# A change to a kernel

A Trainium2 kernel in raw Bass. Each change is traced through the code before it is run; then its result is given, and at the end why.

## The inputs

From the reference program:

~~~python
D_MODEL = 1024
BATCH = 1
SEQ = 256
DEPTH = 2
N_MIXERS = 2
N_HEADS = 16
HEAD_DIM = 64
NSA_KV_GROUPS = 4
NSA_Q_PER_GROUP = N_HEADS // NSA_KV_GROUPS
CMP_BLOCK = 32
CMP_STRIDE = 16
CMP_HIDDEN = 256
SEL_BLOCK = 64
SEL_TOPK = 16
SEL_Q_CHUNK = 64
WINDOW = 512
Q_BLOCK = 128
NUM_BUCKETS = 32
MAX_DISTANCE = 128
D_FF = 2816
RMS_EPS = 1e-6
NEG_INF = -1e30
FORCED_SCORE = 1e9
Q_DIM = N_HEADS * HEAD_DIM
KV_DIM = NSA_KV_GROUPS * HEAD_DIM
NSA_IN_DIM = Q_DIM + 6 * KV_DIM + 3 * N_HEADS
FOX_IN_DIM = 3 * Q_DIM + N_HEADS
N_NSA_LAYERS = (DEPTH + 1) // 2
N_FOX_LAYERS = DEPTH // 2
kernel_name = "nsa_fox_macaron_sandwich_hybrid"
_drawn_inputs = setup_inputs
def setup_inputs(seed: int = 0) -> dict:
    key = jax.random.key(seed)
    ks = jax.random.split(key, 16)
    nrm = lambda k, shape, fan_in: jax.random.normal(k, shape, jnp.float32) * (fan_in ** -0.5)
    dh = HEAD_DIM
    return {
        "x": jax.random.normal(ks[0], (BATCH, SEQ, D_MODEL), jnp.float32),
        "norm_g": 1.0 + 0.05 * jax.random.normal(ks[1], (DEPTH, 6, D_MODEL), jnp.float32),
        "ffn_w_gate": nrm(ks[2], (DEPTH, 2, D_MODEL, D_FF), D_MODEL),
        "ffn_w_up": nrm(ks[3], (DEPTH, 2, D_MODEL, D_FF), D_MODEL),
        "ffn_w_down": nrm(ks[4], (DEPTH, 2, D_FF, D_MODEL), D_FF),
        "rel_bias": 0.5 * jax.random.normal(ks[5], (NUM_BUCKETS, N_HEADS), jnp.float32),
        "nsa_w_in": nrm(ks[6], (N_NSA_LAYERS, D_MODEL, NSA_IN_DIM), D_MODEL),
        "nsa_cmp_pe": 0.1 * jax.random.normal(ks[7], (N_NSA_LAYERS, 2, CMP_BLOCK, dh), jnp.float32),
        "nsa_cmp_w1": nrm(ks[8], (N_NSA_LAYERS, 2, CMP_BLOCK * dh, CMP_HIDDEN), CMP_BLOCK * dh),
        "nsa_cmp_b1": 0.01 * jax.random.normal(ks[9], (N_NSA_LAYERS, 2, CMP_HIDDEN), jnp.float32),
        "nsa_cmp_w2": nrm(ks[10], (N_NSA_LAYERS, 2, CMP_HIDDEN, dh), CMP_HIDDEN),
        "nsa_w_out": nrm(ks[11], (N_NSA_LAYERS, Q_DIM, D_MODEL), Q_DIM),
        "fox_w_in": nrm(ks[12], (N_FOX_LAYERS, D_MODEL, FOX_IN_DIM), D_MODEL),
        "fox_b_f": 2.0 + 0.1 * jax.random.normal(ks[13], (N_FOX_LAYERS, N_HEADS), jnp.float32),
        "fox_w_out": nrm(ks[14], (N_FOX_LAYERS, Q_DIM, D_MODEL), Q_DIM),
    }
def setup_inputs(seed=0):
    import zlib
    import numpy as np
    out = dict(_drawn_inputs(seed))
    spreads = {}
    factors = {'nsa_cmp_b1': 6.62, 'fox_b_f': 30.544}
    for name, (base, spread) in spreads.items():
        noise = np.random.default_rng([zlib.crc32(name.encode()), seed]).standard_normal(out[name].shape)
        drawn = base * np.exp(spread * noise) if base else spread * noise
        out[name] = __import__('jax').numpy.asarray(drawn.astype(out[name].dtype))
    for name, factor in factors.items():
        out[name] = (out[name] * factor).astype(out[name].dtype)
    return out
~~~

## The kernel

This version passes the check below. Parts that the changes do not touch are left out, as marked.

~~~python
from contextlib import ExitStack
import numpy as np
import concourse.bass as bass
from concourse import mybir
F32 = mybir.dt.float32
F32R = mybir.dt.float32r
ALU = mybir.AluOpType
ACT = mybir.ActivationFunctionType
AX = mybir.AxisListType
P = 128
D = 1024
S = 256
KT = D // P
TT = S // P
FF = 2816
UC = 256
NCH = FF // UC
H = 16
DH = 64
G = 4
CB, CS = 32, 16
NC = (S - CB) // CS + 1
# ... lines 23 to 27 left out
RING = 4
# ... lines 29 to 81 left out
def trunk(nc, x, norm_g, w_gate, w_up, w_down, rel_bias, nsa_in, cmp_pe, cmp_w1, cmp_b1, cmp_w2,
          nsa_out, fox_in, fox_bf, fox_out, consts, onehots, out, scratch):
    with ExitStack() as ctx:
        def sb(name, shape, dt=F32):
            return ctx.enter_context(nc.sbuf_tensor(name, shape, dt))
# ... lines 87 to 89 left out
        raw = sb("raw", [P, RING, 2048])
        wlo = nc.alloc_sbuf_tensor_at("wlo", [P, RING, 2048], F32R, offset=ring_at)
        whi = sb("whi", [P, RING, 2048], F32R)
        res = sb("res", [P, TT, D])
        xhl = sb("xhl", [P, KT, 2, S], F32R)
        xhi, xlo = xhl[:, :, 0, :], xhl[:, :, 1, :]
# ... lines 96 to 118 left out
        pairsv = pairs[:, :].rearrange("p (g t) -> p g t", g=G)
        probc = pairs[:, :].rearrange("p (t h c) -> p t h c", t=TT, h=H)
        back = pairs[0:NB + 1, 0:SCORES]
# ... lines 122 to 134 stand in the diff
        vcmp = sb("vcmp", [P, G, DH])
# ... lines 136 to 167 left out
        ps = ctx.enter_context(nc.psum_tensor("ps", [P, 8, 512], F32))
        ident = cst[:, C_ID:C_ID + P]
        YB, GB, UB, OB, MB = 0, 4, 5, 6, 7
        PTB, NGB = YB + 2, YB + 2
        HB = MB
        CMB = [YB + 3, MB]
        raw_in = [sem(f"raw_in{i}") for i in range(RING)]
        early_in = [sem(f"early_in{i}") for i in range(5)]
        w_hi, w_lo, unit_done = sem("w_hi"), sem("w_lo"), sem("unit_done")
        res_in = [sem("res0_in"), sem("res1_in")]
        ident_in, part_hi = sem("ident_in"), sem("part_hi")
# ... lines 179 to 183 left out
        first_in, first_lo = [sem("first0_in"), sem("first1_in")], sem("first_lo")
# ... lines 185 to 190 left out
        xT_ready, xhi_ready, xlo_ready = sem("xT_ready"), sem("xhi_ready"), sem("xlo_ready")
# ... lines 192 to 196 left out
        proj_ready = sem("proj_ready")
# ... lines 198 to 201 left out
        kcmp_zero = sem("kcmp_zero")
        flat_ready, hid_mm, hid_ready, hidR_zero, hidR_ready = sem("flat_ready"), sem("hid_mm"), sem("hid_ready"), sem("hidR_zero"), sem("hidR_ready")
        cmp_mm, cmp_ready = sem("cmp_mm"), sem("cmp_ready")
        flat_pad, part_mm, part_ready = sem("flat_pad"), sem("part_mm"), sem("part_ready")
        sc_keys, sc_copied, sc_mm, sc_step, sc_logits, sc_exp = sem("sc_keys"), sem("sc_copied"), sem("sc_mm"), sem("sc_step"), sem("sc_logits"), sem("sc_exp")
        probc_zero, probc_ready, probcT_mm, probcT_ready = sem("probc_zero"), sem("probc_ready"), sem("probcT_mm"), sem("probcT_ready")
        scores_mm, logits_ready, exp_done = sem("scores_mm"), sem("logits_ready"), sem("exp_done")
        rsum_ready, fac_ready, prob_ready = sem("rsum_ready"), sem("fac_ready"), sem("prob_ready")
        probT_mm, probT_ready, heads_mm = sem("probT_mm"), sem("probT_ready"), sem("heads_mm")
# ... lines 211 to 214 left out
        STAGE0 = {"nsa": 0, "fox": H}
# ... lines 216 to 222 stand in the diff
            if s == NSUB - 1 and post:
# ... lines 224 to 339 left out
        def _(pool):
# ... lines 341 to 367 left out
            def scale_probs(n):
# ... lines 369 to 372 left out
                for a in range(2):
                    for t, (c0, c1) in enumerate(((0, P), (P, SCORES))):
                        p_ = prob[b][:, a, c0:c1]
                        c = H * (1 + n % 2) + 2 * (n // 2) + a
                        g_ = gate[:, t, c:c + 1] if n < H else 1.0
                        last = nc.gpsimd.tensor_scalar(p_, p_, fac[:, b, a, t:t + 1], g_, ALU.mult, ALU.mult)
# ... lines 379 to 386 stand in the diff
            load_gain(0, 1)
            load_gain(1, 0)
            for b in range(4):
                pool.wait_ge(unit_done, 9 + 2 * b)
                pool.dma_start(bias[:, 4 * b:4 * b + 4, :],
                               bass.AP(scratch.tensor, 4 * b * SCORES, [[1, P], [SCORES, 4], [1, S]])).then_inc(bias_in, 16)
            for b in range(4):
                pool.wait_ge(unit_done, 17 + 2 * b)
# ... lines 395 to 398 left out
            def pair_tokens(kv):
# ... lines 400 to 402 left out
                for a in range(2):
                    src = kcv[64 * a:64 * a + 64, kv, :, :]
                    pool.dma_start(pairsv[0:64, a:G:2, :], src).then_inc(pairs_in[kv], 16)
                    pool.dma_start(pairsv[64:128, a:G:2, 0:S - 1], src[:, :, 1:S]).then_inc(pairs_in[kv], 16)
            nc.gpsimd.memset(kcmp[:, :, :, :], 0.0).then_inc(kcmp_zero, 1)
            pool.wait_ge(glo_ready, 1)
            nc.gpsimd.memset(flatv[:, :, G * NC:64], 0.0).then_inc(flat_pad, 1)
            pair_tokens(0)
# ... lines 411 to 417 stand in the diff
            nc.gpsimd.memset(pairs[:, :], 0.0).then_inc(probc_zero, 1)
            for r in range(2):
                pool.wait_ge(unit_done, U0[1] + 7 + r)
                load_w1(1, 2 + r)
                pool.wait_ge(proj_ready, 7 + r)
                for a in range(2):
# ... lines 424 to 429 stand in the diff
                if s + 1 < NSUB:
                    load_gain(s + 1, 0)
                if KINDS[s] == "fox":
                    pool.wait_ge(cum_ready, 1)
                    pool.dma_start(scratch[:, 0:S], cum[0:H, :]).then_inc(cum_out, 16)
                    pool.wait_ge(cum_out, 16)
                    pool.dma_start(bias[:, :, :], bass.AP(scratch.tensor, 0, [[0, P], [SCORES, H], [1, S]])).then_inc(decay_in, 16)
# ... lines 437 to 440 left out
        def _(act):
# ... lines 442 to 449 left out
            def hi_part(u, b):
                cols = slice(1024 * b, 1024 * b + 1024)
                if u < 2:
                    act.wait_ge(raw_in[u] if b else first_in[u], 16)
                elif b == 0:
                    raw_here(u)
                nc.scalar.activation(whi[:, u % RING, cols], raw_of(u)[:, cols], ACT.Copy).then_inc(w_hi if b else part_hi, 1)
# ... lines 457 to 477 left out
            def split_x(s, t):
                for b in range(2):
                    i = 4 * s + 2 * t + b
                    act.wait_ge(xT_ready, i + 1)
                    src = ps[:, YB + 2 * t + b, :].rearrange("p (k n) -> p k n", k=4)
                    nc.scalar.activation(xhi[:, 4 * b:4 * b + 4, t * P:(t + 1) * P], src, ACT.Copy).then_inc(xhi_ready, 1)
# ... lines 484 to 543 left out
            def exps(kind, n):
                b = n % PB
                act.wait_ge(logits_ready, n + 1)
                for a in range(2):
                    for t, (c0, c1) in enumerate(((0, P), (P, SCORES))):
                        p_ = prob[b][:, a, c0:c1]
# ... lines 550 to 568 stand in the diff
                group_hi(N // 2 - 1)
# ... lines 570 to 572 left out
            square_x(0)
# ... lines 574 to 580 stand in the diff
            for s, kind in enumerate(KINDS):
# ... lines 582 to 584 left out
                else:
                    nproj = 10 if kind == "nsa" else 12
                    def evacuate(k):
                        act.wait_ge(unit_done, u0 + k + 1)
# ... lines 589 to 604 left out
                    def scores_out(r):
                        act.wait_ge(sc_keys, r + 1)
                        if r:
                            act.wait_ge(sc_mm, 1)
                        nc.scalar.activation(scoresT, ps[:, OB if r else YB + 2, 0:S], ACT.Copy).then_inc(sc_copied, 1)
                    def compressed_exp(r):
                        act.wait_ge(sc_logits, r + 1)
                        v = sc[:, :, 8 * r:8 * r + 8, :]
                        nc.scalar.activation(v, v, ACT.Exp).then_inc(sc_exp, 1)
                    def gelu(kv):
                        act.wait_ge(hid_mm, kv + 1)
# ... lines 616 to 619 left out
                    for k in range(1, nproj - 1 if kind == "nsa" else nproj):
                        evacuate(k - 1)
                        if k > 1:
# ... lines 623 to 628 stand in the diff
                        if kind == "nsa" and k == 5:
# ... lines 630 to 636 left out
                            nc.scalar.activation(fT[:, 3, :], fT[:, 2, :], ACT.Ln, bias=1.0).then_inc(f_ln, 1)
# ... lines 638 to 649 stand in the diff
                    square(s, 1, 0, b)
# ... lines 651 to 669 left out
        def _(dve):
            def lo(u):
                if u < NUNITS:
                    dve.wait_ge(w_hi, u + 1)
                    nc.vector.tensor_tensor(wlo[:, u % RING, :], raw_of(u), whi[:, u % RING, :].bitcast(F32), ALU.subtract).then_inc(w_lo, 1)
# ... lines 675 to 724 left out
            def split_x(s, t):
                for b in range(2):
                    dve.wait_ge(xhi_ready, 4 * s + 2 * t + b + 1)
                    src = ps[:, YB + 2 * t + b, :].rearrange("p (k n) -> p k n", k=4)
                    at = (slice(None), slice(4 * b, 4 * b + 4), slice(t * P, (t + 1) * P))
                    nc.vector.tensor_tensor(xlo[at], src, xhi[at].bitcast(F32), ALU.subtract).then_inc(xlo_ready, 1)
# ... lines 731 to 812 left out
            def factors(kind, n):
# ... lines 814 to 846 stand in the diff
                        if j < G_:
# ... lines 848 to 856 stand in the diff
            nc.vector.memset(ones_row[:, :], 1.0).then_inc(ones_set, 1)
            norm_input(0, 0)
# ... lines 859 to 868 stand in the diff
                    ffn(s)
                else:
                    nproj = 10 if kind == "nsa" else 12
                    def gather(kv):
                        dve.wait_ge(pairs_in[kv], 64)
                        if kv:
                            dve.wait_ge(part_mm, 1)
# ... lines 876 to 881 left out
                    def heads_part(v, r):
                        return v[:, :, 8 * r:8 * r + 8]
# ... lines 884 to 887 left out
                    def compressed_logits(r):
                        dve.wait_ge(sc_mm, r + 1)
                        dve.wait_ge(bias_in, 64)
                        hs = slice(8 * r, 8 * r + 8)
                        s_ = ps[:, OB if r else YB + 2, S:2 * S].rearrange("p (t h c) -> p t h c", t=TT, c=CS)
                        nc.vector.tensor_tensor(sc[:, 0, hs, 0:c1], s_[:, 0, :, 0:c1], bias_at(hs, P + CB - 1, c1, CS), ALU.add)
                        nc.vector.tensor_scalar(sc[:, 0, hs, c1:NC], s_[:, 0, :, c1:NC], NEG, None, ALU.add)
                        nc.vector.tensor_tensor(sc[:, 1, hs, :], s_[:, 1, :, 0:NC], bias_at(hs, CB - 1, NC, CS), ALU.add).then_inc(sc_step, 1)
                    def compressed_max(r):
                        s_ = heads_part(sc, r)
                        dve.wait_ge(sc_step, 5 * r + 1)
# ... lines 899 to 911 stand in the diff
                                                                  gate[:, t, hs], ALU.mult, ALU.mult)
                        last.then_inc(sc_step, 1)
# ... lines 914 to 920 stand in the diff
                            src = hid[:, m, :]
# ... lines 922 to 938 stand in the diff
                        dve.wait_ge(cross_ready, crossed(kind, k))
                        scale = DH ** -0.5 if is_query(kind, k) else 1.0
                        bank, c_ = bank_of(kind, k), cross_sb(kind, k)
                        m_ = main_of(bank)
                        if kind == "nsa":
                            dst = [kcv[:, 0], kcv[:, 1], qT[:, 0:2, :], qT[:, 2:4, :], kN[:, 0], kN[:, 1], qT[:, 4:6, :], qT[:, 6:8, :]][k - 2]
                            nc.vector.scalar_tensor_tensor(dst, m_, scale, c_, ALU.mult, ALU.add).then_inc(proj_ready, 1)
# ... lines 946 to 954 left out
                    for k in range(1, nproj - 1 if kind == "nsa" else nproj):
# ... lines 956 to 963 left out
                        if kind == "fox" and k >= 9:
# ... lines 965 to 972 stand in the diff
                            if k == 4:
# ... lines 974 to 977 left out
                            if k == 6:
# ... lines 979 to 991 stand in the diff
                        elif k == 3:
# ... lines 993 to 997 left out
                        elif k in (8, 9, 10):
                            r = 0 if k == 8 else 1
                            hs = slice(KT * r, KT * r + KT)
                            if k < 10:
                                dve.wait_ge(decay_in, 16)
                                masked(near[r], bias[:, hs, 0:P])
                            if k != 9:
# ... lines 1005 to 1016 stand in the diff
                for b in range(2):
# ... lines 1018 to 1034 left out
        def _(pe):
            def mm(out_, l, r, start, stop):
                return nc.tensor.matmul(out_, l, r, start=start, stop=stop)
# ... lines 1038 to 1042 left out
            def wcols(slot):
                return [w[:, slot, :].rearrange("p (k n) -> p k n", k=KT) for w in (whi, wlo)]
# ... lines 1045 to 1056 left out
            def tokens(u, slot, bank, tiles=(0, 1), x_parts=None, before={}):
                pe.wait_ge(w_lo, u + 1)
                wh, wl = wcols(slot)
                for t in tiles:
                    for k in range(KT):
                        if k in before:
                            before[k]()
                        if x_parts is not None and k in (0, 4):
                            pe.wait_ge(xlo_ready, x_parts + 1 + k // 4)
                        last = split_mm(ps[:, bank, t * UC:(t + 1) * UC], (xhi[:, k, t * P:(t + 1) * P], xlo[:, k, t * P:(t + 1) * P]),
                                        (wh[:, k, :], wl[:, k, :]), k == 0, k == KT - 1)
                if TT - 1 in tiles:
                    last.then_inc(unit_done, 1)
            def twin_features(u, bank, between=None):
# ... lines 1071 to 1085 stand in the diff
                tile = slice(t * P, (t + 1) * P)
                n = 0
# ... lines 1088 to 1130 left out
            def first_tokens():
                wh, wl = wcols(0)
                o_ = ps[:, GB, 0:UC]
                def products(v, w, b, signal, count):
                    pe.wait_ge(signal, count)
                    for k in range(4 * b, 4 * b + 4):
# ... lines 1137 to 1146 stand in the diff
                wh, wl = wcols(1)
                o_ = ps[:, UB, 0:UC]
                for b in range(2):
                    pe.wait_ge(w_hi if b else part_hi, 2)
                    for k in range(4 * b, 4 * b + 4):
# ... lines 1152 to 1157 stand in the diff
            def row_products(slot, left, k, t, first=False, final=False):
                wh, wl = wrows(slot)
# ... lines 1160 to 1163 left out
            def rows(u, slot, left, first):
                pe.wait_ge(w_lo, u + 1)
# ... lines 1166 to 1213 left out
            def hold_clock(n):
                for _ in range(n):
                    mm(ps[:, GB, 0:P], ident, ident, True, True)
            def open_sublayer(s, product_T=None):
                u0 = U0[s]
                T1 = [lambda: transpose_input(s, 1, (0,)), lambda: transpose_input(s, 1, (1,))]
                if s == 0:
                    pe.wait_ge(ones_set, 1)
                    pe.wait_ge(gain_row_in, 16)
                    for b in range(2):
                        last = mm(ps[:, OB + b, :], ones_row[:, :], gain_row[:, 512 * b:512 * b + 512], True, True)
                    last.then_inc(gain_mm, 1)
# ... lines 1226 to 1235 stand in the diff
                if KINDS[s] == "fox":
                    tokens_high(u0 + 2, OB, 0, True)
                    pair_low(u0, GB, 0)
# ... lines 1239 to 1301 left out
            def gates(bank, c0, c1):
                pe.wait_ge(glo_ready, 1)
                for k in range(KT):
# ... lines 1305 to 1311 stand in the diff
                    pe.wait_ge(proj_ready, PROJ0["nsa"] + 9)
# ... lines 1313 to 1318 stand in the diff
            def compress_fold(kv):
                pe.wait_ge(part_ready, kv + 1)
                for m in range(2):
                    last = mm(ps[:, CMB[kv], HID + m * 64:HID + m * 64 + G * NC], hid_part[:, m * P:(m + 1) * P], cst[:, C_FOLD:C_FOLD + G * NC], True, True)
                last.then_inc(hid_mm, 1)
            def compress_out(kv):
# ... lines 1325 to 1329 left out
                else:
                    pe.wait_ge(hidR_ready, 1)
                    for g in range(G):
                        for m in range(2):
# ... lines 1334 to 1340 stand in the diff
                    return slice(64 * (h % 2), 64 * (h % 2) + 64)
# ... lines 1342 to 1370 left out
                def turn(g, ready={}):
                    for b in range(3):
# ... lines 1373 to 1381 left out
                        last.then_inc(probT_mm, 1)
                def heads(n):
                    b = n % 2
                    pe.wait_ge(probT_ready, 3 * (n // 2) + 2 + b)
# ... lines 1386 to 1388 left out
                    c0 = (pair % (2 // per)) * S
                    final = kind == "fox" or n % 2 == 1
# ... lines 1391 to 1397 stand in the diff
                        if n in (0, 8):
                            pe.wait_ge(probcT_ready, n // 8 + 1)
                        for a in range(2):
                            compressed_head(a)
                    for a in range(2):
                        mm(ps[side(a), HB, c0:c0 + S], values(n, a, 0), probT[:, b, a, 0:S], kind == "fox", False)
# ... lines 1404 to 1418 stand in the diff
                    elif j == G_:
                        pe.wait_ge(logits_ready, n0 + N)
                        out_rows(0, 0)
# ... lines 1422 to 1431 left out
            for s, kind in enumerate(KINDS):
# ... lines 1433 to 1439 left out
                def project(k, between=None):
                    if kind == "nsa" or k > 4:
                        pe.wait_ge(proj_ready, pr0 + k - 1)
                    if by_token(kind, k):
                        tokens(u0 + k, (u0 + k) % RING, bank_of(kind, k))
                    else:
                        twin_features(u0 + k, bank_of(kind, k), between)
# ... lines 1447 to 1463 left out
                if kind == "nsa":
                    def compressed_scores(r):
                        for pair in range(4 * r, 4 * r + 4):
                            c0 = 32 * (pair - 4 * r)
                            last = mm(ps[c0:c0 + 32, OB if r else YB + 2, 0:S], kcmp[:, 2 * pair // G, :, :].rearrange("p a c -> p (a c)"),
                                      qT[:, pair, :], True, True)
                        last.then_inc(sc_keys, 1)
                    def turn_scores(r):
                        pe.wait_ge(sc_copied, r + 1)
# ... lines 1473 to 1483 stand in the diff
                            for t in range(TT):
                                c0 = (g % 2) * S + t * P
                                last = nc.tensor.transpose(ps[:, OB, c0:c0 + P], probc[:, t, G * g:G * g + G, :].rearrange("p h c -> p (h c)"), ident)
                        last.then_inc(probcT_mm, 1)
                    for k in range(3, 9):
# ... lines 1489 to 1498 left out
                        if k == 6:
                            compress_out(0)
# ... lines 1501 to 1518 stand in the diff
        "nsa_cmp_w1", "nsa_cmp_b1", "nsa_cmp_w2", "nsa_w_out", "fox_w_in", "fox_b_f", "fox_w_out"]
# ... lines 1520 to 1534 left out
~~~

## The check

Each version is built for the chip and then run in the instruction-level simulator with its race detector on. The run must end, and the outputs must be finite and agree with the reference within bounds. A version can fail by a data race, a semaphore race, a deadlock, NaN or inf, wrong values, a read of memory that it has not written, or a refusal by the build. The simulator fills memory that was never written with NaN and refuses most reads of bytes that still belong to an earlier tile.

## Change 1, to the kernel above

~~~diff
--- before.py
+++ after.py
@@ -122,13 +122,14 @@
         flat = sb("flat", [P, 1024])
         flatv = flat[:, :].rearrange("p (k n) -> p k n", k=16)
         gw = flat[:, 0:KT * GWC].rearrange("p (k n) -> p k n", k=KT)
-        probcT = flat[:, :].rearrange("p (g t) -> p g t", g=G)
+        probcT_first = sb("probcT_first", [P, 2 * S])
+        probcT = [v[:, c:c + S] for v, c in ((probcT_first, 0), (probcT_first, S), (flat, 2 * S), (flat, 3 * S))]
         ghi = sb("ghi", [P, KT, GWC], F32R)
         glo = sb("glo", [P, KT, GWC], F32R)
         late = sb("late", [P, 4 * SCORES + TT * H * NC + 2 * G * NC])
         probT_buf = late[:, 0:4 * SCORES]
         probT = probT_buf.rearrange("p (b a n) -> p b a n", b=2, a=2)
-        hidR = late[:, 0:1024].rearrange("p (m g r c) -> p m g r c", m=2, g=G, r=4)
+        hidR = flat[:, :].rearrange("p (m g r c) -> p m g r c", m=2, g=G, r=4)
         sc = late[:, 4 * SCORES:4 * SCORES + TT * H * NC].rearrange("p (t h c) -> p t h c", t=TT, h=H)
         hid = late[:, 4 * SCORES + TT * H * NC:4 * SCORES + TT * H * NC + 2 * G * NC].rearrange("p (m n) -> p m n", m=2)
         kcmp = sb("kcmp", [P, G, 2, CS])
@@ -216,7 +217,6 @@
         PAIR0 = {"nsa": 0, "fox": 8}
         PROJ0 = {"nsa": 0, "fox": 10}
         STAGES = {"nsa": H, "fox": H // 2}
-        EARLY_STAGES = {"nsa": 0, "fox": 3}
         def norm_index(s, post, t):
             if s == 0 and not post:
                 return t
@@ -379,8 +379,11 @@
                 last.then_inc(prob_ready, 1)
             nc.gpsimd.memset(half[:, :], -0.5).then_inc(half_set, 1)
             pool.wait_ge(half_set, 1)
-            for t in range(TT):
-                rstd_of(0, 0, t)
+            rstd_of(0, 0, 0)
+            pool.wait_ge(first_in[1], 16)
+            pool.wait_ge(part_hi, 1)
+            nc.gpsimd.tensor_copy(whi[:, 1, 0:1024], raw[:, 1, 0:1024]).then_inc(part_hi, 1)
+            rstd_of(0, 0, 1)
             pool.wait_ge(pre_evac, 1)
             pool.dma_start(scratch, vec[:, :]).then_inc(vec_out, 16)
             pool.wait_ge(vec_out, 16)
@@ -411,7 +414,6 @@
             pair_tokens(1)
             pool.wait_ge(part_mm, 1)
             load_w1(1, 0)
-            nc.gpsimd.memset(probT_buf[:, 0:1024], 0.0).then_inc(hidR_zero, 1)
             pool.wait_ge(unit_done, U0[1] + 6)
             load_w1(1, 1)
             pool.wait_ge(flat_ready, 2)
@@ -424,6 +426,9 @@
                     pool.dma_start(kX[64 * (1 - a):64 * (1 - a) + 64, r, :, :], kN[64 * a:64 * a + 64, r, :, :]).then_inc(kx_in[r], 16)
             for n in range(H):
                 scale_probs(n)
+                if n == 1:
+                    pool.wait_ge(part_mm, 2)
+                    nc.gpsimd.memset(flat[:, :], 0.0).then_inc(hidR_zero, 1)
             between_sublayers(1)
             for s in range(2, NSUB):
                 load_gain(s, 1)
@@ -550,19 +555,17 @@
                         last = nc.scalar.activation(p_, p_, ACT.Exp, bias=nmax[:, b, a, t:t + 1], scale=-1.0,
                                                     accum_out=ssum[:, b, a, t:t + 1])
                 last.then_inc(exp_done, 1)
-            def attend(kind, out_unit, after_exps):
+            def attend(kind, out_unit):
                 n0, p0, N = STAGE0[kind], PAIR0[kind], STAGES[kind]
                 per = 2 if kind == "nsa" else 1
                 def group_hi(g):
                     act.wait_ge(heads_mm, n0 + 2 * g + 2)
                     k, m = 2 * g // per, 2 // per
                     nc.scalar.activation(xhi[:, k:k + m, :], ps[:, HB, 0:m * S].rearrange("p (k n) -> p k n", k=m), ACT.Copy).then_inc(ohi_ready, m)
-                for i in range(EARLY_STAGES[kind], N):
+                for i in range(4, N):
                     if i > 4 and i % 2 == 1:
                         group_hi(i // 2 - 2)
                     exps(kind, n0 + i)
-                    if i in after_exps:
-                        after_exps[i]()
                 hi(out_unit)
                 group_hi(N // 2 - 2)
                 hi(out_unit + 1)
@@ -574,7 +577,6 @@
             for b in range(2):
                 hi_part(0, b)
             split_x(0, 0)
-            hi_part(1, 0)
             square_x(1)
             hi_part(1, 1)
             split_x(0, 1)
@@ -623,6 +625,8 @@
                             hi(u0 + k + 2)
                         if kind == "fox" and k >= 9:
                             exps(kind, H + k - 9)
+                        if kind == "fox" and k == 11:
+                            exps(kind, H + 3)
                         if kind == "nsa" and k == 3:
                             act.wait_ge(gates_mm, 1)
                             nc.scalar.activation(gate_e, ps[0:48, NGB, 0:S], ACT.Exp, scale=-1.0).then_inc(gate_exp, 1)
@@ -638,12 +642,20 @@
                     if kind == "nsa":
                         scores_out(0)
                         evacuate(8)
+                        compressed_exp(0)
+                        exps(kind, 0)
                         hi(u0 + 11)
+                        evacuate(9)
+                        exps(kind, 1)
+                        scores_out(1)
                         part_out(1)
                         gelu(1)
-                        compressed_exp(0)
-                    evacuate(nproj - 1)
-                    attend(kind, u0 + nproj + 2, {5: lambda: scores_out(1), 8: lambda: compressed_exp(1)} if kind == "nsa" else {})
+                        exps(kind, 2)
+                        exps(kind, 3)
+                        compressed_exp(1)
+                    else:
+                        evacuate(nproj - 1)
+                    attend(kind, u0 + nproj + 2)
                     for k in range(2, 3):
                         hi(u0 + nproj + k + 2)
                 for b in range(2):
@@ -814,33 +826,33 @@
                 b = n % PB
                 dve.wait_ge(exp_done, n + 1)
                 nc.vector.reciprocal(fac[:, b], ssum[:, b]).then_inc(fac_ready, 1)
-            def attend(kind, out_unit, after_logits, before_turned={}):
+            def attend(kind, out_unit, after_logits={}, before_turned={}, after_turned={}):
                 n0, p0, N = STAGE0[kind], PAIR0[kind], STAGES[kind]
                 per = 2 if kind == "nsa" else 1
-                def turned_out(g):
-                    for b in range(3):
-                        dve.wait_ge(probT_mm, 3 * g + b + 1)
-                        if g:
-                            dve.wait_ge(heads_mm, 2 * g)
-                        nc.vector.tensor_copy(probT_buf[:, 512 * b:512 * b + 512], ps[:, GB + b, :]).then_inc(probT_ready, 1)
+                def turned_out(g, b):
+                    dve.wait_ge(probT_mm, 3 * g + b + 1)
+                    if g:
+                        dve.wait_ge(heads_mm, 2 * g)
+                    nc.vector.tensor_copy(probT_buf[:, 512 * b:512 * b + 512], ps[:, GB + b, :]).then_inc(probT_ready, 1)
                 def group_lo(g):
                     k, m = 2 * g // per, 2 // per
                     dve.wait_ge(ohi_ready, p0 + k + m)
                     nc.vector.tensor_tensor(xlo[:, k:k + m, :], ps[:, HB, 0:m * S].rearrange("p (k n) -> p k n", k=m), xhi[:, k:k + m, :].bitcast(F32),
                                             ALU.subtract).then_inc(olo_ready, m)
                 G_ = N // 2
-                for i in range(EARLY_STAGES[kind], 4):
-                    logits(kind, n0 + i)
-                    if i in after_logits:
-                        after_logits[i]()
-                    if i:
-                        factors(kind, n0 + i - 1)
                 for j in range(2, G_ + 2):
+                    g = n0 // 2 + j - 2
                     if j in before_turned:
                         before_turned[j]()
-                    turned_out(n0 // 2 + j - 2)
+                    turned_out(g, 0)
+                    if j <= G_:
+                        factors(kind, n0 + 2 * j - 2)
+                    turned_out(g, 1)
                     if j >= 3:
                         group_lo(j - 3)
+                    turned_out(g, 2)
+                    if j in after_turned:
+                        after_turned[j]()
                     if j <= G_:
                         factors(kind, n0 + 2 * j - 1)
                     for i in (2 * j, 2 * j + 1):
@@ -848,9 +860,7 @@
                             logits(kind, n0 + i)
                         if i in after_logits:
                             after_logits[i]()
-                    if j < G_:
-                        factors(kind, n0 + 2 * j)
-                    elif j == G_:
+                    if j == G_:
                         lo(out_unit)
                 lo(out_unit + 1)
                 group_lo(G_ - 1)
@@ -859,10 +869,10 @@
             lo_part(0, 0)
             split_x(0, 0)
             lo_part(0, 1)
+            norm_input(0, 1)
             lo_part(1, 0)
-            norm_input(0, 1)
+            split_x(0, 1)
             lo_part(1, 1)
-            split_x(0, 1)
             for s, kind in enumerate(KINDS):
                 u0 = U0[s]
                 if kind == "ffn":
@@ -899,13 +909,15 @@
                         nc.vector.tensor_reduce(heads_part(cmx, r), s_, AX.X, ALU.max).then_inc(sc_step, 1)
                         dve.wait_ge(sc_step, 5 * r + 2)
                         nc.vector.tensor_tensor(s_, s_, spread(cmx, r), ALU.subtract).then_inc(sc_logits, 1)
-                    def compressed_probs(r):
+                    def compressed_sums(r):
                         s_ = heads_part(sc, r)
-                        hs = slice(8 * r, 8 * r + 8)
                         dve.wait_ge(sc_exp, r + 1)
                         nc.vector.tensor_reduce(heads_part(csum, r), s_, AX.X, ALU.add).then_inc(sc_step, 1)
                         dve.wait_ge(sc_step, 5 * r + 3)
                         nc.vector.reciprocal(heads_part(cfac, r), heads_part(csum, r)).then_inc(sc_step, 1)
+                    def compressed_probs(r):
+                        s_ = heads_part(sc, r)
+                        hs = slice(8 * r, 8 * r + 8)
                         dve.wait_ge(sc_step, 5 * r + 4)
                         for t in range(TT):
                             last = nc.vector.scalar_tensor_tensor(cfac[:, t, hs], cfac[:, t, hs], cst[:, C_VALID + t:C_VALID + t + 1],
@@ -914,7 +926,7 @@
                         dve.wait_ge(sc_step, 5 * r + 5)
                         dve.wait_ge(probc_zero, 1)
                         nc.vector.tensor_tensor(heads_part(probc, r)[:, :, :, 0:NC], s_, spread(cfac, r), ALU.mult).then_inc(probc_ready, 1)
-                    def first_compressed():
+                    def hidden_rows():
                         dve.wait_ge(hid_ready, 2)
                         dve.wait_ge(hidR_zero, 1)
                         for m in range(2):
@@ -922,17 +934,15 @@
                             src = bass.AP(src.tensor, src.offset, [list(src.ap[0]), [NC, G], [0, 4], [1, NC]])
                             last = nc.vector.tensor_copy(hidR[:, m, :, :, 0:NC], src)
                         last.then_inc(hidR_ready, 1)
-                        compressed_probs(0)
-                        join(9)
                     def compressed_values():
                         dve.wait_ge(cmp_mm, 2)
                         nc.vector.tensor_copy(vcmp[:, :, :], ps[:, MB, 0:256].rearrange("p (g d) -> p g d", g=G)).then_inc(cmp_ready, 1)
                     def first_transposed():
                         dve.wait_ge(probcT_mm, 1)
-                        nc.vector.tensor_copy(probcT[:, 0:2, :], ps[:, OB, :].rearrange("p (g n) -> p g n", g=2)).then_inc(probcT_ready, 1)
+                        nc.vector.tensor_copy(probcT_first[:, :], ps[:, OB, :]).then_inc(probcT_ready, 1)
                     def later_transposed():
                         dve.wait_ge(probcT_mm, 2)
-                        nc.vector.tensor_copy(probcT[:, 2:4, :], ps[:, OB, :].rearrange("p (g n) -> p g n", g=2)).then_inc(probcT_ready, 1)
+                        nc.vector.tensor_copy(flat[:, 2 * S:4 * S], ps[:, OB, :]).then_inc(probcT_ready, 1)
                     def join(k):
                         if by_token(kind, k):
                             return
@@ -965,8 +975,17 @@
                             logits(kind, H + k - 9)
                             if k >= 10:
                                 factors(kind, H + k - 10)
+                            if k == 11:
+                                logits(kind, H + 3)
                         if kind == "nsa" and k == 4:
                             gather(0)
+                        if kind == "nsa" and k == 7:
+                            dve.wait_ge(cmp_mm, 1)
+                            dve.wait_ge(kcmp_zero, 1)
+                            for r in range(2):
+                                half_ = slice(64 * r, 64 * r + 64)
+                                last = nc.vector.tensor_copy(kcmp[half_, :, r, 0:NC], ps[half_, CMB[0], 384:384 + G * NC].rearrange("p (g c) -> p g c", g=G))
+                            last.then_inc(cmp_ready, 1)
                         if k > 1:
                             lo(u0 + k + 2)
                         if kind == "nsa":
@@ -979,13 +998,6 @@
                                 dve.wait_ge(gateT_mm, 1)
                                 nc.vector.tensor_copy(gate[:, :, :], ps[:, NGB, S:S + 96].rearrange("p (t n) -> p t n", t=TT)).then_inc(gate_ready, 1)
                                 gather(1)
-                            if k == 7:
-                                dve.wait_ge(cmp_mm, 1)
-                                dve.wait_ge(kcmp_zero, 1)
-                                for r in range(2):
-                                    half_ = slice(64 * r, 64 * r + 64)
-                                    last = nc.vector.tensor_copy(kcmp[half_, :, r, 0:NC], ps[half_, CMB[0], 384:384 + G * NC].rearrange("p (g c) -> p g c", g=G))
-                                last.then_inc(cmp_ready, 1)
                             if k == 8:
                                 compressed_logits(0)
                                 compressed_max(0)
@@ -1005,12 +1017,25 @@
                                 masked(bias[:, hs, P:S], bias[:, hs, P:S])
                     if kind == "nsa":
                         join(8)
-                        attend(kind, u0 + nproj + 2, {0: lambda: lo(u0 + 11), 1: first_compressed, 2: compressed_values, 3: first_transposed,
-                                                      8: lambda: compressed_max(1), 11: lambda: compressed_probs(1)},
-                               {4: lambda: compressed_logits(1), 6: later_transposed})
+                        logits(kind, 0)
+                        compressed_sums(0)
+                        compressed_probs(0)
+                        factors(kind, 0)
+                        logits(kind, 1)
+                        first_transposed()
+                        join(9)
+                        lo(u0 + 11)
+                        factors(kind, 1)
+                        logits(kind, 2)
+                        compressed_logits(1)
+                        compressed_max(1)
+                        hidden_rows()
+                        logits(kind, 3)
+                        attend(kind, u0 + nproj + 2, {7: lambda: compressed_sums(1), 9: lambda: compressed_probs(1)},
+                               {6: later_transposed}, {2: compressed_values})
                     else:
                         join(nproj - 1)
-                        attend(kind, u0 + nproj + 2, {})
+                        attend(kind, u0 + nproj + 2)
                 if s + 1 < NSUB:
                     u = U0[s + 1]
                     lo_half(u, 0)
@@ -1071,15 +1096,14 @@
                 pe.wait_ge(w_hi, u + 1)
                 wh, wl = wcols(u % RING)
                 for a in range(2):
-                    if a == 1 and between:
-                        between()
-                    cols = slice(a * P, (a + 1) * P)
                     for k in range(KT):
-                        mm(ps[:, bank + a, 0:2 * S], wh[:, k, cols], xhl[:, k, :, :].rearrange("p b n -> p (b n)"), k == 0, False)
-                    if a == 0:
-                        pe.wait_ge(w_lo, u + 1)
+                        mm(ps[:, bank + a, 0:2 * S], wh[:, k, a * P:(a + 1) * P], xhl[:, k, :, :].rearrange("p b n -> p (b n)"), k == 0, False)
+                if between:
+                    between()
+                pe.wait_ge(w_lo, u + 1)
+                for a in range(2):
                     for k in range(KT):
-                        last = mm(ps[:, bank + a, 0:S], wl[:, k, cols], xhi[:, k, :], False, k == KT - 1)
+                        last = mm(ps[:, bank + a, 0:S], wl[:, k, a * P:(a + 1) * P], xhi[:, k, :], False, k == KT - 1)
                 last.then_inc(unit_done, 1)
             def twin_high(u, bank, t, before={}):
                 wh = wcols(u % RING)[0]
@@ -1137,10 +1161,10 @@
                         mm(o_, v[:, k, 0:P], w[:, k, :], v is xhi and w is wh and k == 0, v is xhi and w is wl and k == KT - 1)
                 pe.wait_ge(part_hi, 1)
                 products(xhi, wh, 0, xhi_ready, 1)
+                products(xhi, wl, 0, first_lo, 1)
+                products(xlo, wh, 0, xlo_ready, 1)
                 pe.wait_ge(w_hi, 1)
                 products(xhi, wh, 1, xhi_ready, 2)
-                products(xhi, wl, 0, first_lo, 1)
-                products(xlo, wh, 0, xlo_ready, 1)
                 products(xlo, wh, 1, xlo_ready, 2)
                 products(xhi, wl, 1, w_lo, 1)
             def second_tokens():
@@ -1152,6 +1176,18 @@
                         for v in (xhi, xlo):
                             mm(o_, v[:, k, 0:P], wh[:, k, :], k == 0 and v is xhi, False)
                 transpose_input(0, 1)
+                (gh, gl), g_ = wcols(0), ps[:, GB, UC:2 * UC]
+                for b in range(2):
+                    pe.wait_ge(xhi_ready, 3 + b)
+                    for k in range(4 * b, 4 * b + 4):
+                        mm(g_, xhi[:, k, P:2 * P], gh[:, k, :], k == 0, False)
+                for k in range(KT):
+                    mm(g_, xhi[:, k, P:2 * P], gl[:, k, :], False, False)
+                for b in range(2):
+                    pe.wait_ge(xlo_ready, 3 + b)
+                    for k in range(4 * b, 4 * b + 4):
+                        last = mm(g_, xlo[:, k, P:2 * P], gh[:, k, :], False, k == KT - 1)
+                last.then_inc(unit_done, 1)
                 pe.wait_ge(w_lo, 2)
                 for k in range(KT):
                     mm(o_, xhi[:, k, 0:P], wl[:, k, :], False, k == KT - 1)
@@ -1226,10 +1262,8 @@
                     pe.wait_ge(ident_in, 16)
                     hold_clock(2)
                     transpose_input(s, 0)
-                    hold_clock(3)
                     first_tokens()
                     second_tokens()
-                    tokens(u0, u0 % RING, GB, (1,), 4 * s + 2)
                     tokens(u0 + 1, (u0 + 1) % RING, UB, (1,))
                     return
                 pair_high(u0, GB, 0, 4 * s)
@@ -1305,7 +1339,7 @@
                     last = split_mm(ps[0:c1 - c0, bank, 0:S], (ghi[:, k, c0:c1], glo[:, k, c0:c1]), (xhi[:, k, :], xlo[:, k, :]),
                                     k == 0, k == KT - 1)
                 last.then_inc(gates_mm, 1)
-            def compress_hidden(kv):
+            def compress_hidden(kv, between=None):
                 pe.wait_ge(flat_ready, kv + 1)
                 pe.wait_ge(w1_in[kv], 64)
                 if kv:
@@ -1313,6 +1347,8 @@
                 else:
                     pe.wait_ge(flat_pad, 1)
                 for k in range(16):
+                    if between and k == 8:
+                        between()
                     half_ = slice(64 * (k % 2), 64 * (k % 2) + 64)
                     last = mm(ps[half_, CMB[kv], 0:HID], flatv[:, k, :], w1[:, k, :], k < 2, k >= 14)
                 last.then_inc(part_mm, 1)
@@ -1334,7 +1370,7 @@
                             last = mm(ps[:, MB, g * DH:(g + 1) * DH], hidR[:, m, g, :, :].rearrange("p r c -> p (r c)"),
                                       w2v[:, m, :], m == 0, m == 1)
                 last.then_inc(cmp_mm, 1)
-            def attend(kind, after_scores, after_heads, out_rows, out_opening, free, project=None, nproj=0):
+            def attend(kind, opening, after_turn, after_heads, out_rows, out_opening, free):
                 n0, p0, N = STAGE0[kind], PAIR0[kind], STAGES[kind]
                 per = 2 if kind == "nsa" else 1
                 def side(h):
@@ -1391,7 +1427,7 @@
                     compressed = kind == "nsa" and n % 2 == 0
                     def compressed_head(a):
                         g, r = n // G, 32 * ((n - n % 2 + a) % G)
-                        mm(ps[side(a), HB, c0:c0 + S], vcmp[r:r + 32, g, :], probcT[r:r + 32, g, :], True, False)
+                        mm(ps[side(a), HB, c0:c0 + S], vcmp[r:r + 32, g, :], probcT[g][r:r + 32, :], True, False)
                     if compressed:
                         if n == 0:
                             pe.wait_ge(cmp_ready, 2)
@@ -1404,15 +1440,12 @@
                     for a in range(2):
                         last = mm(ps[side(a), HB, c0 + P:c0 + S], values(n, a, 1), probT[:, b, a, S:SCORES], False, final)
                     last.then_inc(heads_mm, 1)
-                for i in range(4):
-                    scores(n0 + i)
-                    if i < EARLY_STAGES[kind]:
-                        project(nproj - EARLY_STAGES[kind] + i)
-                    if i in after_scores:
-                        after_scores[i]()
+                opening(scores)
                 G_ = N // 2
                 for j in range(2, G_ + 2):
                     turn(n0 // 2 + j - 2, free.get(j, {}))
+                    if j in after_turn:
+                        after_turn[j]()
                     if j < G_:
                         for i in (2 * j, 2 * j + 1):
                             scores(n0 + i)
@@ -1473,11 +1506,6 @@
                         for t in range(TT):
                             last = nc.tensor.transpose(ps[:, OB if r else YB + 2, S + t * P:S + (t + 1) * P], scoresT[:, t * P:(t + 1) * P], ident)
                         last.then_inc(sc_mm, 1)
-                    def last_projection():
-                        project(9, lambda: compress_fold(1))
-                    def second_compressed():
-                        pe.wait_ge(proj_ready, pr0 + 10)
-                        compressed_scores(1)
                     def compressed_T(r):
                         pe.wait_ge(probc_ready, r + 1)
                         for g in (2 * r, 2 * r + 1):
@@ -1501,18 +1529,36 @@
                         if k == 7:
                             pe.wait_ge(cmp_ready, 1)
                             compressed_scores(0)
-                    attend(kind, {0: lambda: compress_hidden(1), 1: last_projection, 2: lambda: compress_out(1), 3: lambda: compressed_T(0)},
-                           {2: second_compressed, 3: lambda: turn_scores(1), 5: lambda: compressed_T(1)}, out_rows, out_opening,
-                           {2: {0: lambda: pe.wait_ge(proj_ready, pr0 + nproj), 2: lambda: pe.wait_ge(probcT_ready, 1)},
-                            3: {2: lambda: pe.wait_ge(sc_copied, 2)}, 4: {2: lambda: pe.wait_ge(sc_step, 6)},
-                            6: {2: lambda: pe.wait_ge(probcT_ready, 2)}})
+                    def opening(scores):
+                        def second_stage():
+                            scores(1)
+                            compressed_T(0)
+                        def second_keys():
+                            pe.wait_ge(proj_ready, pr0 + 10)
+                            pe.wait_ge(probcT_ready, 1)
+                            compressed_scores(1)
+                        scores(0)
+                        project(9, second_stage)
+                        compress_hidden(1, second_keys)
+                        scores(2)
+                        compress_fold(1)
+                        turn_scores(1)
+                        scores(3)
+                    attend(kind, opening, {2: lambda: compress_out(1)}, {5: lambda: compressed_T(1)}, out_rows, out_opening,
+                           {2: {2: lambda: pe.wait_ge(sc_step, 6)}, 6: {2: lambda: pe.wait_ge(probcT_ready, 2)}})
                 else:
                     for k in range(3, nproj - 3):
                         if k >= 4:
                             project(k)
                         if k == 3:
                             gates(YB, 48, GWC)
-                    attend(kind, {}, {}, out_rows, out_opening, {2: {b: lambda b=b: pe.wait_ge(proj_ready, pr0 + nproj - 1 + b // 2) for b in (0, 2)}}, project, nproj)
+                    def opening(scores):
+                        for i in range(4):
+                            scores(H + i)
+                            if i != 2:
+                                project(9 + (i + 1) // 2)
+                    attend(kind, opening, {}, {}, out_rows, out_opening,
+                           {2: {b: lambda b=b: pe.wait_ge(proj_ready, pr0 + nproj - 1 + b // 2) for b in (0, 2)}})
                 close_sublayer(u0 + nproj + 1, [heads_of(k) for k in range(1, 4)],
                                lambda i: pe.wait_ge(olo_ready, PAIR0[kind] + 2 * i + 4), next_T(s), 1)
 _INS = ["x", "norm_g", "ffn_w_gate", "ffn_w_up", "ffn_w_down", "rel_bias", "nsa_w_in", "nsa_cmp_pe",
~~~

### Trace

1. Hunks, in order.
- `probcT` becomes a list of four [P, 256] views, two in the new `probcT_first` and two in `flat[:, 512:1024]`. `hidR` moves from `late` to `flat`. `EARLY_STAGES` goes.
- Pool: takes the first half of `whi` slot 1 and an increment of `part_hi`. The `hidR_zero` memset moves behind `scale_probs(1)`.
- ACT: `hi_part(1, 0)` goes. The NSA opening is reordered, and fox gains `exps(H + 3)` at k=11.
- DVE: `turned_out` is split per bank, `factors` moves, `compressed_probs` is split, the NSA opening is written out, and the kcmp copy comes earlier at k=7.
- PE: `twin_features` does both high halves first. `first_tokens` is reordered, unit 0's tile 1 moves into `second_tokens`, and `opening` replaces `after_scores`. The `free` waits change.

2. `part_hi`. ACT's `hi_part(0, 0)` makes 1. Pool waits for 1, copies raw slot 1, and makes 2. PE waits `part_hi` 2 for b=0 and `w_hi` 2 for b=1. The two increments are ordered by Pool's own wait, and Pool also waits `first_in[1]` 16. The operands are SBUF, legal for Pool. The body of `lo_part` is left out. No count is skipped.

3. Can the start deadlock? Pool: rstd 0, copy, rstd 1. ACT reaches `square_x(1)` after `split_x(0, 0)`, which needs only rstd 0. DVE runs `norm_input(0, 1)` before `lo_part(1, 0)`, so PE's `transpose_input(0, 1)` is fed. `split_x(0, 1)` follows it on both engines. Nothing closes a cycle.

4. `first_tokens` still begins with `products(xhi, wh, 0, ...)`, whose k=0 is the start, and ends with xhi·wl at k=7. Tile 1 then starts in GB columns 256:512 after columns 0:256 are complete. By the Trainium skill's PSUM page a start clears bits, not data, so tile 0 survives. The open UB group is in another bank. Waits on `xhi_ready` and `xlo_ready` are 3 and 4, which are i=2 and 3 plus one. `unit_done` is still 1 and then 2.

5. `probcT` bytes. Stage n uses g = n // 4. Groups 0 and 1 read `probcT_first` columns 0:256 and 256:512, filled by a 512-wide copy of OB. Groups 2 and 3 read flat 512:768 and 768:1024. Heads 0 and 8 wait `probcT_ready` 1 and 2. The extra 2 KiB per partition cannot be judged, since the total has left-out members.

6. `hidR` in `flat`: 2·4·4·32 = 1024 columns. Pool's memset waits `part_mm` 2, so `compress_hidden(1)` has finished with `flatv`. `hidden_rows` waits `hidR_zero`; PE waits `hidR_ready`. `later_transposed` overwrites the m=1 half at j=6, after `compressed_values` waited `cmp_mm` 2 at j=2. The old zeroing of `probT_buf` is not missed: three copies of 512 fill all 1536 columns.

7. The NSA opening as a wait graph. PE: scores(0), project(9) high, scores(1), `compressed_T(0)`, project(9) low, `compress_hidden(1)` with `second_keys` at k=8, scores(2), fold, `turn_scores(1)`, scores(3). DVE: logits(0), sums, probs, factors(0), logits(1), `first_transposed`, join(9), lo, factors(1), logits(2), compressed logits and max, `hidden_rows`, logits(3). ACT: exp(0), exps(0), evacuate(9), exps(1), `scores_out(1)`, `part_out(1)`, gelu(1), exps(2), exps(3), exp(1). `second_keys` needs `proj_ready` 10 and `probcT_ready` 1, both earlier on DVE than anything needing `part_mm` 2. Pool reaches the memset after factors(1), which DVE issues before `hidden_rows`. `w_lo` for unit u0+9 was made at k=7. No cycle.

8. `sc_step`: r=0 gives 1 (logits), 2 (max), 3 (sums), 4 (reciprocal), 5 (factor); r=1 starts at 6. DVE issues them in that order, so `free` {2: {2: sc_step 6}} means OB has been read by `compressed_logits(1)`. The dropped turn wait on `proj_ready` 10 is now in `second_keys`.

9. OB and MB. `compressed_T(0)` enters OB once `probc_ready` is 1, which DVE makes after join(8). `compressed_scores(1)` waits `probcT_ready` 1. MB is guarded by the printed `proj_ready` 9 in `compress_hidden(1)`; `compress_out(1)` follows `hidR_ready`, thus gelu(1). heads(0) waits `cmp_ready` 2.

10. Which bank does scores(1) write? Turns use GB to OB and heads use MB, leaving YB to YB+3, so stage 1 probably lands in YB+2 and YB+3. YB+2 columns 256:512 are read by `compressed_logits(0)` at DVE k=8. Formerly `compress_hidden(1)`, with `proj_ready` 9 from join(8), stood before scores(1) and ordered that read. Now only project(9)'s `proj_ready` 8 stands there, and join(7) may precede the read. Whether `scores` itself waits `sc_step` or the like is in left-out lines 1342 to 1370. This stays open as a possible PSUM race, not shown by printed lines.

11. YB+3 under scores(1): its kcmp source was read before `cmp_ready` 1, which PE waits at k=7. That bank is free.

12. `factors` coverage. NSA: 0 and 1 in the opening, then 2j−2 and 2j−1 for j=2..8 give 2..15. Fox: H and H+1 at k=10 and 11, then H+2..H+7. Stage 4's exp at j=3 needs logits(4) from j=2, which was issued. `group_lo(j-3)` needs heads issued at j−1. At j=9 only turned copies and group 6 remain, then group 7. All waits are met.

13. Fox opening: i=0, 1, 3 project 9, 10, 11; scores(H+3) precedes 11. DVE at k=11 runs logits(H+2), factors(H+1), logits(H+3), and ACT exps(H+2), exps(H+3), then evacuate(11). Counts match.

14. `twin_features`: both banks start at k=0 and end with the low products, each bank a separate zero region. `w_lo` is waited before any `wl` read.

15. Weighing. The printed waits close the semaphore counts, the alias of `flat` and the cycles. The riskiest access is scores(1) into YB+2 against `compressed_logits(0)`; its closing line, if any, is left out. The riskiest new access that does close is `hidR` in `flat`, by `part_mm` 2 and `cmp_mm` 2. The forecast is a pass, with a data race as the main alternative.

Verdict before the run: it passes the check (chance of passing: 64 in 100).

### Result

The version passed the check. It also gave the right result on a Trainium2 chip.

## Why change 1 passed

A near version failed with a data race:

~~~text
RaceCondition: Single-core race (core 0)
WRITE(flat) without proper synchronization with prior op READ(flat) which is PE instruction #1443, but this WRITE is only synchronized with PE instructions through #1426.
Prior Instruction I-4988 :  PE Matmult wait:S[proj_ready]>=9 out=[dt.float32@ps_set+3584:[[4096, 64], [1, 256]]] in=[dt.float32@big_set:[[4096, 128], [1, 256]], dt.float32@flat_set:[[1024, 128], [1, 64]]] start_tensor_calc=True stop_tensor_calc=False tile_size=(128, 64) tile_position=(0, 0) 
Current Instruction I-2251 : DVE TensorCopy wait:S[probcT_mm]>=1 out=[dt.float32@flat_set:[[1024, 128], [1, 512]]] in=[dt.float32@ps_set+3072:[[4096, 128], [1, 512]]]  update:S[probcT_ready]++1
~~~

From that version to this one (the hunks that bear on the fault; 3 others are left out):

~~~diff
--- before.py
+++ after.py
@@ -123,5 +123,6 @@
         flatv = flat[:, :].rearrange("p (k n) -> p k n", k=16)
         gw = flat[:, 0:KT * GWC].rearrange("p (k n) -> p k n", k=KT)
-        probcT = flat[:, :].rearrange("p (g t) -> p g t", g=G)
+        probcT_first = sb("probcT_first", [P, 2 * S])
+        probcT = [v[:, c:c + S] for v, c in ((probcT_first, 0), (probcT_first, S), (flat, 2 * S), (flat, 3 * S))]
         ghi = sb("ghi", [P, KT, GWC], F32R)
         glo = sb("glo", [P, KT, GWC], F32R)
@@ -937,8 +940,8 @@
                     def first_transposed():
                         dve.wait_ge(probcT_mm, 1)
-                        nc.vector.tensor_copy(probcT[:, 0:2, :], ps[:, OB, :].rearrange("p (g n) -> p g n", g=2)).then_inc(probcT_ready, 1)
+                        nc.vector.tensor_copy(probcT_first[:, :], ps[:, OB, :]).then_inc(probcT_ready, 1)
                     def later_transposed():
                         dve.wait_ge(probcT_mm, 2)
-                        nc.vector.tensor_copy(probcT[:, 2:4, :], ps[:, OB, :].rearrange("p (g n) -> p g n", g=2)).then_inc(probcT_ready, 1)
+                        nc.vector.tensor_copy(flat[:, 2 * S:4 * S], ps[:, OB, :]).then_inc(probcT_ready, 1)
                     def join(k):
                         if by_token(kind, k):
@@ -1425,5 +1428,5 @@
                     def compressed_head(a):
                         g, r = n // G, 32 * ((n - n % 2 + a) % G)
-                        mm(ps[side(a), HB, c0:c0 + S], vcmp[r:r + 32, g, :], probcT[r:r + 32, g, :], True, False)
+                        mm(ps[side(a), HB, c0:c0 + S], vcmp[r:r + 32, g, :], probcT[g][r:r + 32, :], True, False)
                     if compressed:
                         if n == 0:
~~~

The easiest place to break is `first_transposed()`. The new opening has PE run `compressed_T(0)` inside `project(9, second_stage)`, ahead of `compress_hidden(1, second_keys)`. `probcT_mm` 1 therefore says nothing about that function's sixteen matmuls, which read `flatv`. DVE must also copy before they all finish, because `second_keys` waits `probcT_ready` 1 at k == 8.

In the near version the copy went to `probcT[:, 0:2, :]`, which is `flat` columns 0:512. The message pairs I-2251, the DVE write waiting `probcT_mm` 1, with I-4988, a PE read of `flat` into offset 3584 = 7·512, bank MB = `CMB[1]`. PE is synchronized only through #1426, and the read is #1443. Here the copy goes to `probcT_first`, and `compressed_head` reads `probcT[g]`.

The rule, from the code and the message, is that a wait covers PE only up to the matmul that increments. Before change 1, `compress_hidden(1)` stood ahead of `compressed_T(0)`, so the same wait covered it.

The later writes to `flat` are ordered. Pool's memset waits `part_mm` 2, `hidden_rows` waits `hidR_zero`, and `later_transposed` follows the `cmp_mm` 2 wait. Moving `hidR` out of `late` also keeps `turned_out` off rows that `compress_out(1)` still reads. Where the near version kept `hidR` is not printed; left in `late` under this opening, that pair would be a likely race.

The trace in hindsight. The forecast was right. Steps 5 to 7 carried it: the first copy goes to its own buffer, `hidR` in `flat` is guarded by `part_mm` 2 and `cmp_mm` 2, and `probcT_ready` 1 precedes the need for `part_mm` 2. Step 5 did not say why `probcT_first` had to exist: `compress_hidden(1)` reads `flat` after `compressed_T(0)`. Step 6 did not name the overlap of the old `hidR` with `turned_out`. Steps 10 and 11 guessed the score banks from left-out lines. The pass settles that the checker saw no race there and that the added 2 KiB fits; the line that orders YB+2 is not printed.

To carry over. When a change moves a producer ahead of another reader of a reused buffer, check that the semaphore guarding the overwrite is incremented after that reader's last matmul, or that the overwrite now goes to separate bytes.
